# A change to a kernel

A Trainium2 kernel in raw Bass. Each change is traced through the code before it is run; then its result is given, and at the end why.

## The inputs

From the reference program:

~~~python
D_MODEL = 1024
BATCH = 1
SEQ = 512
DEPTH = 1
CHUNK = 64
N_PREV_CHUNKS = 8
BAND = (N_PREV_CHUNKS + 1) * CHUNK
HEAD_DIM = 64
H_A = 8
H_B = 4
V_DIM_B = 2 * HEAD_DIM
W_A = H_A * HEAD_DIM
QK_B = H_B * 2 * HEAD_DIM
W_B = H_B * V_DIM_B
REL_CLIP = 128
N_REL = 2 * REL_CLIP + 1
ROT_DIM = HEAD_DIM // 4
ROPE_THETA = 500000.0
D_FF = 4 * D_MODEL
Q_BLOCK = 128
LN_EPS = 1e-5
RMS_EPS = 1e-5
NEG_INF = -1e30
DEEPNORM_ALPHA = (2.0 * DEPTH) ** 0.25
DEEPNORM_BETA = (8.0 * DEPTH) ** -0.25
N_GATES = 2
IN_COLS = 3 * W_A + 2 * QK_B + W_B + N_GATES * D_MODEL
GDN_HEADS = 4
GDN_HEAD_DIM = 128
GDN_WIDTH = GDN_HEADS * GDN_HEAD_DIM
GDN_CONV = 4
GDN_CHUNK = 64
DIL_HEADS = 8
DIL_HEAD_DIM = 64
DIL_WIDTH = DIL_HEADS * DIL_HEAD_DIM
DIL_PATTERNS = ((128, 1), (512, 4), (2048, 16))
BAND_BLOCK = 128
MIX_WIDTH = GDN_WIDTH + DIL_WIDTH
IN_COLS_2 = 3 * GDN_WIDTH + GDN_WIDTH + 2 * GDN_HEADS + 3 * DIL_WIDTH
D_FF_2 = 2816
FFN_CONV = 3
EPS = 1e-6
_drawn_inputs = setup_inputs
def setup_inputs(seed=0):
    out = dict(first_inputs(seed))
    for name, value in second_inputs(seed + 1).items():
        if name != "x":
            out[name + "_2"] = value
    return out
def setup_inputs(seed=0):
    import zlib
    import numpy as np
    out = dict(_drawn_inputs(seed))
    spreads = {}
    factors = {'b_gate': 5.35,
     'rel_bias': 2.824,
     'lambda_q1': 64.0,
     'lambda_q2': 3.346,
     'lambda_k2': 5.142,
     'subln_g': 3.553,
     'norm1_w_2': 3.73,
     'gdn_norm_w_2': 6.157,
     'norm2_w_2': 10.81,
     'final_norm_w_2': 8.017}
    for name, (base, spread) in spreads.items():
        noise = np.random.default_rng([zlib.crc32(name.encode()), seed]).standard_normal(out[name].shape)
        drawn = base * np.exp(spread * noise) if base else spread * noise
        out[name] = __import__('jax').numpy.asarray(drawn.astype(out[name].dtype))
    for name, factor in factors.items():
        out[name] = (out[name] * factor).astype(out[name].dtype)
    return out
~~~

## The kernel

This version passes the check below. Parts that the changes do not touch are left out, as marked.

~~~python
import math
from contextlib import ExitStack
import numpy as np
import concourse.bass as bass
from concourse import mybir
F32 = mybir.dt.float32
F32R = mybir.dt.float32r
I32 = mybir.dt.int32
ALU = mybir.AluOpType
ACT = mybir.ActivationFunctionType
AX = mybir.AxisListType
S = 512
D = 1024
ALPHA = 2.0 ** 0.25
LAM_INIT = 0.8 - 0.6 * math.exp(-0.3 * 0)
NEG = -1e30
LOW = -3e38
PCOLS = {}
_at = 0
for _name, _n in (("b_gate", 16), ("ln1_g", 8), ("ln1_b", 8), ("ln2_g", 8), ("ln2_b", 8), ("n1", 8), ("n2", 8),
                  ("nf", 8), ("conv", 48), ("fconv", 132), ("subln", 1), ("gdn", 1)):
    PCOLS[_name] = _at
    _at += _n
NP = _at
NROW = 4 * 64 + 8
C_ID, C_PERM, C_MEAN, C_ONE, C_DIAG = range(5)
G_TRI, G_BLK, G_H0, G_H1, G_INC, G_ID, G_LEV = range(7)
N_G = G_LEV + 6
def shape_constants():
    p = np.arange(128)[:, None]
    f = np.arange(128)[None, :]
    c = np.zeros((128, 5, 128), np.float32)
    c[:, C_ID] = p == f
    for base in (0, 64):
        for m in range(8):
            c[base + m + 8, C_PERM, base + m] = -1.0
            c[base + m, C_PERM, base + m + 8] = 1.0
    c[:, C_MEAN] = 1.0 / D
    c[:, C_ONE] = 1.0
    c[:, C_DIAG] = np.where((f // 64) <= (p // 64), 0.0, NEG)
    g = np.zeros((128, N_G, 128), np.float32)
    same = (p // 64) == (f // 64)
    g[:, G_TRI] = same & (p <= f)
    g[:, G_BLK] = same
    g[:, G_H0] = p < 64
    g[:, G_H1] = p >= 64
    i, j = p % 64, np.arange(64)[None, :]
    g[:, G_INC, :64] = np.where(i <= j, 0.0, NEG)
    g[:, G_ID, :64] = i == j
    g[:, G_ID, 64:72] = (p % 32) == np.arange(8)[None, :]
    for n in range(6):
        s = 1 << n
        g[:, G_LEV + n, :64] = ((i // (2 * s)) == (j // (2 * s))) & ((i % (2 * s)) < s) & ((j % (2 * s)) >= s)
    strips = np.zeros((128, 2, 512), np.float32)
    j = np.arange(512)[None, :]
    strips[:, 0, 384:] = c[:, C_DIAG]
    dist = p + 384 - j
    mult = ((dist >= 0) & (dist <= 128)).astype(np.float64)
    mult += (dist >= 0) & (dist % 4 == 0)
    mult += (dist >= 0) & (dist % 16 == 0)
    strips[:, 1] = np.where(mult > 0, np.log(np.maximum(mult, 1)), NEG)
    d = np.arange(128) % 64
    inv = (np.float32(500000.0) ** (-np.arange(0, 16, 2, dtype=np.float32) / np.float32(16))).astype(np.float32)
    freq = np.where(d < 16, inv[d % 8], np.float32(0)).astype(np.float32)[:, None]
    return c.reshape(128, -1), g.reshape(128, -1), strips.reshape(128, -1), freq
PANELS = [("w_in", i) for u in range(4) for i in (u, 4 + u, 8 + u)]
PANELS += [("w_in", i) for u in range(4) for i in (12 + u, 16 + u, 20 + u)]
PANELS += [("w_in", 24 + i) for i in range(16)]
PANELS += [("w_ab", i) for i in range(8)]
PANELS += [("w_o", i) for i in range(8)]
def ff_order(total, group, ahead):
    seq, done, groups = [], 0, -(-total // group)
    for g in range(groups):
        want = min(total, group * (g + 1) + ahead)
        while done < want:
            seq.append(("up", done))
            done += 1
        seq.append(("down", g))
    return seq
# ... lines 80 to 83 left out
CONVS = (4, 5, 6, 7, 0, 1, 2, 3, 8, 9, 10, 11)
QKV_2 = [(u, j) for u in range(8, 12) for j in range(3)]
def qkv_2(u, j):
    return "w_in_2", 16 + 4 * j + u - 8
# ... lines 88 to 98 left out
NTH = {p: n for n, p in enumerate(PANELS)}
RAW = 4
HL = 4
BEGUN = 3
LOW_AT = 3
def steps_of(name):
    return {"w_down_end": 6}.get(name, 8)
def k_order(name):
    return (4, 5, 6, 7, 0, 1, 2, 3) if name == "w_o_2" else tuple(range(steps_of(name)))
STEPS_A, STEPS_B, STEPS_GATE = 1, 2, 2
STEPS_UNIT = (2, 1, 1, 2, 1, 1)
STEPS_DECAYS = (2, 3, 3)
STEPS_INVERSE = (6, 6)
STEPS_SCAN = (8, 8)
def order_of_work():
    work, side, later = [], [], []
    st = {"loads": 0, "splits": 0, "lows": 0, "taken": 0, "done": 0}
    def do(*item):
        work.append(item)
    def flush():
        while later:
            later.pop(0)()
    def run(gens, n):
        while n > 0 and gens:
            try:
                next(gens[0])
                n -= 1
            except StopIteration:
                gens.pop(0)
    def load_weights():
        do("load", st["loads"])
        st["loads"] += 1
    def ready_weights(upto):
        while st["splits"] < min(len(PANELS), upto) and st["splits"] - HL < st["done"]:
            while st["loads"] < min(len(PANELS), st["splits"] + RAW):
                load_weights()
            do("split", st["splits"])
            st["splits"] += 1
    def low_weights(upto=None):
        while st["lows"] < (st["splits"] if upto is None else min(upto, st["splits"])):
            do("low", st["lows"])
            st["lows"] += 1
    def take(name, i):
        n = st["taken"]
        assert PANELS[n] == (name, i), (PANELS[n], name, i)
        ready_weights(n + HL)
        if st["lows"] <= n:
            low_weights()
        st["taken"] += 1
        return n
    def project(name, i, steps=0, flush_at=3, then=None, between=()):
        n = take(name, i)
        many = steps_of(name)
        do("panel", n)
        for p, k in enumerate(k_order(name)):
            do("mm", n, k)
            if p == many - 1:
                st["done"] = n + 1
            if p == LOW_AT:
                low_weights()
            if p == flush_at:
                flush()
            for q, *item in between:
                if q == p:
                    do(*item)
            if p < many - 1:
                run(side, steps * (p + 1) // many - steps * p // many)
        if then is not None:
            do(*then)
        run(side, steps - steps * (many - 1) // many)
        return n
# ... lines 170 to 230 left out
    def unit_a(u):
        do("strip", u)
        yield from heads(u)
    def unit_b(u):
# ... lines 235 to 249 left out
        do("feat", u)
    def start(to, unit, u):
        do("vturn", u)
        to.append(unit(u))
    def rope_tables():
        do("angles")
        yield
        for table in ("cos", "sin"):
            do("turns", table)
            yield
            do("rest", table)
            yield
            do(table)
# ... lines 263 to 274 left out
            do("ring", "P", (0, 1))
            do("ring", "S", (3, 2))
        later.append(lambda u=u: start(side, unit_a, u))
    do("lambda")
    run(tables, 9)
    do("subln")
    for u in range(4, 8):
        n = project("w_in", 8 + u, STEPS_B)
        do("ropein", n)
        later.append(lambda n=n: do("rope", n))
        n = project("w_in", 12 + u, STEPS_B)
        do("ropein", n)
        later.append(lambda n=n: do("rope", n))
        n = project("w_in", 16 + u, STEPS_B)
        do("plain", n)
        later.append(lambda u=u: start(side, unit_b, u))
    do("halfgate")
    for i in range(16):
        n = project("w_in", 24 + i, STEPS_GATE)
        do("gate", n)
    run(side, 999)
    do("ring", "P", (1, 2, 4, 0))
# ... lines 297 to 303 left out
        for half in (range(4), range(4, 8)):
# ... lines 305 to 314 left out
    def residual(name, tag, sums):
        first = project_first([(name, i) for i in range(BEGUN)])
        for i in range(8):
            n = first[i] if i < BEGUN else project(name, i)
            do(tag, n)
            do("sum", sums, i)
# ... lines 321 to 354 left out
    for kind, i in FF1:
# ... lines 356 to 374 left out
    def conv_ends_at(j):
        return j if j < 5 else 2 * j - 5
# ... lines 377 to 439 left out
    def gdn_decays():
        for i in range(8):
            for kind, h in (("decay1", i), ("decay2", i - 1), ("lower", i - 2), ("level1", i - 4)):
                if 0 <= h < 4:
                    do(kind, h)
            if i in (5, 7):
                do("inv0", (5, 7).index(i))
            yield
# ... lines 448 to 472 left out
    def gdn_scan():
        for s in range(10):
            if s > 0:
                do("scan1", s)
                if s > 1:
                    do("sqg", s - 1)
                yield
            if s < 8:
                do("scan2", s)
                yield
    def last_units():
        yield from heads(10)
        yield from heads(11)
    def in_turn(live):
        while live:
            for g in list(live):
                try:
                    next(g)
                except StopIteration:
                    live.remove(g)
            yield
# ... lines 494 to 517 left out
    def taps3():
        m = started.pop(0)
        do("taps3", m)
        if m >= 22:
            later.append(lambda: do("gated2", m - 22))
    def conv3(m):
        do("conv3", m)
        if started:
            taps3()
        started.append(m)
    for kind, i in FF2:
# ... lines 529 to 560 left out
WORK = order_of_work()
RANK = {}
# ... lines 563 to 566 left out
def at(*item):
    return RANK[item]
SHARED = {
# ... lines 570 to 606 left out
}
VALUES = {}
for _shared, _kinds in SHARED.items():
    _count = 0
    for _item in WORK:
        for _name in _kinds.get(_item, _kinds.get(_item[0], ())):
            _count += 1
            VALUES[(_name, *_item)] = _shared, _count
RING_OF = {"panel": "P", "panelb": "P", "score": "S", "babank": "S", "baturn": "S", "vturn": "T", "turn": "T",
           "rope": "T", "feat": "T", "obank": "O", "vtok": "O", "means": "O", "lnrows": "O", "rmsrows": "O",
           "lnmean": "S", "lnstat": "X", "rmsstat": "X", "tokens2": "U", "turnk": "U", "turnq": "U", "decay1": "D", "kk": "S",
           "kq": "T", "inv0": "D", "inva": "I", "invb": "I", "solve": "I", "solvek": "I",
           "scan1": "C", "scan2": "C", "scano": "Q", "scan2odd": "Q", "gated": "T", "sums2": "S", "rowcopy": "X", "idle": "S"}
SECOND = {"decay2": ("kk", "kq"), "scan2": ("scan2odd",)}
PAIRED = ("inv0", "inva", "invb", "solve", "solvek")
def place_banks():
    rings, bank, before, holds = {"X": (5,), "Q": (7,), "U": (7,)}, {}, {}, {}
    turn = dict.fromkeys("PSTOXQUCDI", 0)
    def place(item):
        ring = RING_OF[item[0]]
        b = rings[ring][turn[ring] % len(rings[ring])]
        turn[ring] += 1
        bank[item] = b
        before[item] = holds.get(b)
        holds[b] = item
    for item in WORK:
# ... lines 633 to 653 left out
BANK, BEFORE = place_banks()
def unit_kind(u):
    return "heads" if u < 4 or u >= 8 else "maps"
def panel_of(u, j):
    return NTH["w_in", 4 * j + u] if u < 4 else NTH["w_in", 12 + 4 * j + u - 4] if u < 8 else NTH["w_in_2", 16 + 4 * j + u - 8]
HOMES = {u: (8 + u % 4, 12 + u % 4, 20 + u % 2, 16 + u % 4) for u in range(8)}
HOMES |= {8: (29, 30, 31, 28), 9: (36, 37, 31, 39), 10: (40, 41, 31, 42), 11: (43, 44, 31, 35)}
XF = 49
SCORES = [x for x in WORK if x[0] == "score"]
TURNS = [x for x in WORK if x[0] == "turn"]
SCORE_NO = {x: r for r, x in enumerate(SCORES)}
TURN_NO = {x: r for r, x in enumerate(TURNS)}
N_AB = 64
N_AB_TURNS = 48
def p_home(u, i):
    r = SCORE_NO["score", u, i]
    return (22 if u < 8 else XF if u < 10 else 24) + r % 4
def pt_home(u, i):
    r = TURN_NO["turn", u, i]
    return ((26, 27, 28, 48) if u < 8 else (XF + 4, XF + 5, XF + 6, XF + 7) if u < 10 else (32, 33, 34, XF + 10))[r % 4]
LEVELS = []
# ... lines 675 to 679 left out
def unit_of(n):
    return UNIT_OF[n]
UNIT_OF = {panel_of(u, j): (u, j) for u in range(12) for j in range(3)}
GATE_HOMES = (41, 42, 43, 44, 45, 46, 47, 32, 33, 34, 35, 20, 21, 37, 38, 39)
STRIP_B, COS, SIN, ANG, TURN = 36, 37, 38, 39, 40
JUNK = 31
SUM1, SUM2, SQ, SUM1_ALL = 22, 23, 24, 27
RELU, SQUARE = 28, 31
CG, WBA, R1 = 45, 44, 38
KTM, VTM, QTM, GK, GQ = 0, 4, 8, 12, 16
CU, CT, BAF = 20, 23, 28
DEC, EG, LT, AT, GT = 32, 8, 24, 20, 32
STATE, UU, STRIP_D = 8, 10, 48
Z, ZZ, JUNK_D = (29, 30, 36, 37), (28, 39), 46
X2 = 12
U3, C3, R2, R3 = 24, 27, 39, 40
HID = [(2 * j, 2 * j + 1) for j in range(8)] + [(32, 33)]
HID2 = [(16 + 2 * j, 17 + 2 * j) for j in range(9)]
SM = {}
_at = 0
for _name, _n in (("soft", 96), ("freq", 1), ("lam", 8), ("lt", 128), ("sub", 1), ("half", 16), ("warm", 1), ("ss", 32),
                  ("ln", 32), ("rms", 16), ("cw", 48), ("rn", 32), ("ba", 32), ("bet", 16), ("al", 16), ("e1", 16),
                  ("w1", 16), ("gg", 16), ("ngc", 16), ("gam", 16), ("kend", 16), ("gend", 32), ("ea", 4), ("tmp1", 16),
                  ("gs", 64), ("nf", 1), ("gains", 16)):
    SM[_name] = _at
    _at += _n
N_SM = _at
class Waits:
    def __init__(self, e):
        self.e, self.seen = e, {}
    def wait_ge(self, sem, value):
        if value > self.seen.get(sem.name, 0):
            self.e.wait_ge(sem, value)
            self.seen[sem.name] = value
class Signals(dict):
    def __init__(self, nc, ctx):
        super().__init__()
        self.nc, self.ctx = nc, ctx
    def __missing__(self, name):
        self[name] = self.ctx.enter_context(self.nc.semaphore(f"s_{name}"))
        return self[name]
def build(nc, a, out):
    ctx = ExitStack()
    with ctx:
        def sb(name, shape, dt=F32):
            return ctx.enter_context(nc.sbuf_tensor(name, shape, dt))
        Fm = sb("Fm", [128, 49, 512])
        Rm = sb("Rm", [128, 22, 512], F32R)
        with nc.sbuf_tensor("Xr", [128, 12, 512], F32R) as Xr:
            pass
        Xf = sb("Xf", [128, 12, 512])
        Wraw = sb("Wraw", [128, RAW, 1024])
        Whi = sb("Whi", [128, HL, 1024], F32R)
        Wlo = sb("Wlo", [128, HL, 1024], F32R)
        CC = sb("CC", [128, 5, 128])
        par = sb("par", [128, NP])
        rowp = sb("rowp", [128, NROW])
        sm = sb("sm", [128, N_SM])
        banks = [ctx.enter_context(nc.psum_tensor(f"bank{i}", [128, 512], F32)) for i in range(8)]
        SG = Signals(nc, ctx)
        def sig(name, *item):
            shared, value = VALUES[(name, *item)]
            return SG[shared], value
        ident, perm, mean_m, ones, diagm = (CC[:, i, :] for i in (C_ID, C_PERM, C_MEAN, C_ONE, C_DIAG))
        x2_dram = a["x2_scratch"]
        def F(i):
            return Fm[:, i, :] if i < XF else Xf[:, i - XF, :]
        def R(i):
            return Rm[:, i, :] if i < 22 else Xr[:, i - 22, :]
        def G(i):
            return Xf[:, i, :]
        def bank(*item):
            return banks[BANK[item]][:, :]
        def small(name, first=0, n=1):
            return sm[:, SM[name] + first:SM[name] + first + n]
        def col(name, i=0):
            return par[:, PCOLS[name] + i:PCOLS[name] + i + 1]
        def cg(n):
            return F(CG + n // 4)[:, 128 * (n % 4):128 * (n % 4) + 128]
        def by_tile(ap):
            return ap.rearrange("p (t f) -> p t f", t=4)
        def every_tile(ap, n=128):
            return ap.unsqueeze(1).broadcast_to([128, 4, n])
        def each_column(ap, n=128):
            return ap.unsqueeze(2).broadcast_to([128, 4, n])
        def tiles4():
            return [(i, slice(128 * i, 128 * i + 128)) for i in range(4)]
        def square(t):
            return slice(64 * t, 64 * t + 64)
        def half(r):
            return slice(64 * r, 64 * r + 64)
        def squares(p):
            return [(2 * p + m, t, m ^ r) for r in range(2) for t in range(4) for m in range(2)]
        def decay_mask(h):
            return G(8 + 3 * (h // 2))[:, 256 * (h % 2):256 * (h % 2) + 256]
        def inverse(h):
            return G(3 * h + 1)
        XT, XN = slice(0, 256), slice(256, 512)
        def chunks_at(s):
            return [(2 * p + m, s - m) for p in range(2) for m in range(2) if 0 <= s - m < 8]
        def pair(h):
            return slice(128 * (h // 2), 128 * (h // 2) + 128)
        def by_pair(ap):
            return ap.rearrange("p (q c) -> p q c", q=2)
        def scan_home(s):
            b = (s // 2) % 4
            return Fm[:, VTM + s % 2:VTM + s % 2 + 3:2, 128 * b:128 * b + 128]
        def rows_at(s):
            return half(0) if s == 0 else half(1) if s in (1, 8) else slice(0, 128)
        def scan_u(h, c):
            if c == 0:
                return F(VTM + h)[half(0), 0:128]
            return F(UU + (c + h % 2) % 2)[half(c % 2), pair(h)]
        def soft(u, name, i, n=1):
            c = 48 * (u % 2) + 8 * ("mx", "nm", "su", "rs", "cf").index(name) + i
            return small("soft", c, n)
        def gated_home(k):
            return 24 + 2 * k if k < 4 else 16 + 2 * (k - 4)
        def head_home(u):
            return 16 + 2 * u if u < 4 else gated_home(u - 4)
# ... lines 800 to 840 left out
        def low_part(n):
            return SG["w_lo"], at("low", n)
# ... lines 843 to 867 left out
        def let_go(item):
# ... lines 869 to 876 left out
                return [sig("baf", "baf")]
            if kind == "baturn":
                return [sig("ba", "baturn")]
            if kind == "sums2":
                return [sig("gs", "gates2", 4)]
            if kind == "vturn":
                return [(SG["vt"], at(*item))]
            if kind == "turn":
                return [(SG["pt"], at(*item))]
            if kind == "rope":
                return [(SG["ropesin"], at(*item))]
            if kind == "feat":
                return [(SG["feat_hi"], at(*item)), (SG["feat_lo"], at(*item))]
            if kind == "obank":
                return [(SG["head_hi"], at("headout", *i)), (SG["head_lo"], at("headout", *i))]
            if kind == "vtok":
                return [(SG["vnormed"], at(*item))]
            if kind == "means":
                return [(SG["centred"], at("centre", i[0], 7))]
            if kind == "lnrows":
# ... lines 897 to 940 left out
        def made(u, j):
            n = panel_of(u, j)
            if u >= 8:
                return SG["scaled"], at("scaled", u, j)
            if u >= 4 and j < 2:
                return SG["roped"], at("rope", n)
            return SG["plain"], at("plain", n)
        def p_freed(u, i):
            if unit_kind(u) == "heads":
                return SG["turned"], at("turn", u, i)
            if i % 2:
                return SG["mixed_p"], at("mix", u, i)
            return SG["turned"], at("turn", u, i + 1)
        def pt_freed(u, i):
            if unit_kind(u) == "heads":
                return SG["valued"], at("value", u, i // 2)
            return SG["vtoked"], at("vtok", u, i)
        def rope_home(n):
            u, j = unit_of(n)
            return HOMES[u][j]
        def affined(norm, j):
            if norm == 0 or j % 2:
                return SG["affine"], at("affine", norm, j)
            return SG["affine_v"], at("affinev", norm, j)
        def sum_src(tag, j):
            return F(j if tag < 3 else X2 + j)
        def summed(tag, j):
            if tag == 0:
                return SG["mixed"], at("mixed", NTH["w_o", j])
            if tag == 1:
                return SG["down"], at("down", NTH["w_ff2", 24 + j])
            if tag == 2:
                return affined(1, j)
            if tag == 3:
                return SG["mixed2"], at("mixed2", NTH["w_o_2", j])
            return SG["down2"], at("down2", NTH["w_down_end", j])
        def sq_rank(tag, j):
            return 7 * tag + j - 1
        def sq_freed(r):
            tag, j = r // 7, r % 7 + 1
            return (SG["sum2"], 6 * tag + j) if j < 7 else (SG["sum2_last"], tag + 1)
        def stat_used(tag):
            return sig("lnstat", "lnstat", tag - 1) if tag < 3 else sig("rmsstat", "rmsstat", tag - 1)
        def level_home(h, n):
            return (EG if n % 2 else DEC) + h
        def level_made(h, n):
            return SG["level"], LEVELS.index((h, n)) + 1
        def c3_freed(r):
            j = r // 2
            return (SG["hid2_lo"], at("gated2", j)) if r % 2 == 0 else (SG["hidden2"], at("gated2", j))
        def q_freed(w, u, j):
            if 4 <= u < 8 and j < 2:
                w.wait_ge(SG["scored"], at("score", u - 4, 7))
            if 2 <= u < 8 and j == 2:
                w.wait_ge(SG["vturned"], at("vturn", u - 2))
        def tensor_engine(e):
            w = Waits(e)
            def mm(o, l, r, first=True, last=True):
                return e.matmul(o, l, r, start=first, stop=last)
            def tr(o, x):
                return e.transpose(o, x, ident)
            def bank_free(*item):
                if BEFORE[item] is not None:
                    for s, v in let_go(BEFORE[item]):
                        w.wait_ge(s, v)
            for what, *i in WORK:
# ... lines 1007 to 1050 left out
                elif what == "vturn":
                    u, = i
                    w.wait_ge(*made(u, 2))
                    bank_free("vturn", u)
                    w.wait_ge(SG["consts"], 80)
                    b, v = bank("vturn", u), F(HOMES[u][2])
                    for _, s in tiles4():
                        m = tr(b[:, s], v[:, s])
                    m.then_inc(SG["vturned"], 1)
                elif what == "rope":
                    n, = i
                    w.wait_ge(SG["ropein"], at("ropein", n))
                    bank_free("rope", n)
                    w.wait_ge(SG["consts"], 80)
                    mm(bank("rope", n), perm, F(rope_home(n))).then_inc(SG["permuted"], 1)
                elif what == "score":
                    u, j = i
                    t, m = j // 2, j % 2
                    n = 128 * (t + 1)
                    w.wait_ge(*made(u, 0))
                    w.wait_ge(*made(u, 1))
                    bank_free("score", u, j)
                    mm(bank("score", u, j)[:, 0:n], F(HOMES[u][0])[64 * m:64 * m + 64, 128 * t:128 * t + 128],
                       F(HOMES[u][1])[64 * m:64 * m + 64, 0:n]).then_inc(SG["scored"], 1)
                elif what == "turn":
# ... lines 1076 to 1082 left out
                    bank_free("turn", u, j)
                    w.wait_ge(SG["consts"], 80)
                    b = bank("turn", u, j)
                    for k in range(j // 2 + 1):
# ... lines 1087 to 1094 left out
                    o, vv = bank("obank", u), by_tile(F(HOMES[u][3]))
# ... lines 1096 to 1106 left out
                    o, pt, vv = bank("vtok", u, j)[:, 0:128], F(pt_home(u, j)), by_tile(F(HOMES[u][3]))
# ... lines 1108 to 1110 left out
                elif what == "feat":
                    u, = i
                    w.wait_ge(SG["rmsed"], at("rmsb", u))
                    w.wait_ge(*sig("sub", "subln"))
                    bank_free("feat", u)
                    b, src = bank("feat", u), F(29 + u % 2)
# ... lines 1117 to 1119 left out
                elif what == "means":
# ... lines 1121 to 1124 left out
                    w.wait_ge(*summed(norm, 7))
                    mm(bank("means", norm), mean_m, sum_src(norm, 7), False, True).then_inc(SG["p_norm"], 1)
                elif what == "lnmean":
                    norm, = i
# ... lines 1129 to 1345 left out
        def scalar_engine(e):
            w = Waits(e)
            def act(o, x, func=ACT.Copy, **kw):
                return e.activation(o, x, func, **kw)
            def panel(n):
                w.wait_ge(SG["panel"], n + 1)
                return bank("panel", n)
            for what, *i in WORK:
# ... lines 1354 to 1364 left out
                elif what == "plain":
# ... lines 1366 to 1368 left out
                    q_freed(w, u, j)
                    act(F(HOMES[u][j]), b, scale=0.125 if j == 0 else 1.0).then_inc(SG["plain"], 1)
                elif what == "ropein":
                    n, = i
                    b = panel(n)
                    u, j = unit_of(n)
                    q_freed(w, u, j)
                    act(F(HOMES[u][j]), b, scale=0.125 if j == 0 else 1.0).then_inc(SG["ropein"], 1)
                elif what == "vturn":
                    u, = i
# ... lines 1379 to 1384 left out
                elif what == "exp":
                    u, t = i
                    w.wait_ge(SG["neg"], at("exp", u, t))
                    for j in (2 * t, 2 * t + 1):
                        p = F(p_home(u, j))[:, 0:128 * (t + 1)]
                        act(p, p, ACT.Exp, bias=soft(u, "nm", j), accum_out=soft(u, "su", j)).then_inc(SG["exped"], 1)
                elif what == "turn":
                    u, j = i
# ... lines 1393 to 1398 left out
                elif what == "headout":
                    u, = i
                    w.wait_ge(SG["valued"], at("value", u, 3))
                    act(R(head_home(u)), bank("obank", u)).then_inc(SG["head_hi"], 1)
                elif what == "cos":
                    w.wait_ge(*sig("angle", "rest", "cos"))
                    act(F(COS), F(COS), ACT.Sin).then_inc(SG["a_small"], 1)
                elif what == "sin":
                    w.wait_ge(*sig("angle", "rest", "sin"))
                    act(F(SIN), F(SIN), ACT.Sin).then_inc(SG["a_small"], 1)
                elif what == "lambda":
                    w.wait_ge(*sig("lam_sums", "lambda"))
                    act(small("lam", 2, 2), small("lam", 0, 2), ACT.Exp).then_inc(SG["a_small"], 1)
                elif what == "rmsb":
                    u, = i
                    w.wait_ge(SG["vnormed"], at("vtok", u, 7))
                    src, junk = F(29 + u % 2), F(JUNK)
                    for t, s in tiles4():
                        act(junk[:, 0:128], src[:, s], ACT.Square,
                            accum_out=small("ss", 4 * (u % 2) + t)).then_inc(SG["sq_b"], 1)
                        w.wait_ge(SG["sq_b"], 4 * (u - 4) + t + 1)
                    w.wait_ge(SG["ssr_b"], at("rmsb", u))
                    v = small("ss", 4 * (u % 2), 4)
                    act(v, v, ACT.Sqrt).then_inc(SG["rs_b"], 1)
                elif what == "feat":
                    u, = i
                    w.wait_ge(SG["feated"], at("feat", u))
                    act(R(16 + 2 * u).rearrange("p (r n) -> p r n", n=4), bank("feat", u).rearrange("p (n r) -> p r n", n=4),
                        scale=small("sub")).then_inc(SG["feat_hi"], 1)
                elif what == "gate":
                    n, = i
                    j = PANELS[n][1] - 24
                    b = panel(n)
                    w.wait_ge(*sig("half", "halfgate"))
                    if 7 <= j < 11:
                        w.wait_ge(SG["masked"], at("score", 3, 7))
                    if 11 <= j < 13:
                        w.wait_ge(SG["vturned"], at("vturn", 7))
                    if j >= 13:
                        w.wait_ge(SG["roped"], at("rope", panel_of(7, 1)))
                    act(F(GATE_HOMES[j]), b, ACT.Tanh, bias=small("half", j), scale=0.5).then_inc(SG["gate"], 1)
                elif what == "merge":
                    j, = i
                    w.wait_ge(SG["gates_added"], at("merge", j))
                    act(R(2 * j), F(GATE_HOMES[j])).then_inc(SG["merged_hi"], 1)
                elif what == "sum":
                    tag, j = i
                    w.wait_ge(*summed(tag, j))
                    if j == 7:
                        w.wait_ge(SG["consts"], 80)
                        act(small("warm"), ones[:, 0:1], ACT.Sqrt)
                    if j == 0:
# ... lines 1451 to 1464 left out
                elif what == "affine":
# ... lines 1466 to 1468 left out
                    w.wait_ge(SG["y_hi" if norm == 0 else "x2_hi"], j + 1)
                    act(F(j), F(j), ACT.Identity, bias=col(b, j), scale=col(g, j)).then_inc(SG["affine"], 1)
                elif what == "splity":
                    j, = i
                    w.wait_ge(SG["normed"], at("normed", 0, j))
                    act(R(16 + 2 * j), F(j), ACT.Identity, bias=col("ln1_b", j), scale=col("ln1_g", j)).then_inc(SG["y_hi"], 1)
                elif what == "relu2":
                    j, = i
# ... lines 1477 to 1628 left out
        def vector_engine(e):
            w = Waits(e)
            steps = [0]
            def tt(o, x, y, op):
                return e.tensor_tensor(o, x, y, op)
            def ts(o, x, s1, op0, s2=None, op1=None):
                if op1 is None:
                    return e.tensor_scalar(o, x, s1, None, op0)
                return e.tensor_scalar(o, x, s1, s2, op0, op1)
            def stt(o, x, s, y, op0, op1):
                return e.scalar_tensor_tensor(out=o, in0=x, scalar=s, in1=y, op0=op0, op1=op1)
            def own(instruction):
                steps[0] += 1
                instruction.then_inc(SG["v_step"], 1)
                w.wait_ge(SG["v_step"], steps[0])
            def panel(n, item="panel"):
                w.wait_ge(SG["panel"], n + 1)
                return bank(item, n)
            for what, *i in WORK:
# ... lines 1648 to 1657 left out
                elif what == "angles":
                    w.wait_ge(SG["consts"], 80)
                    own(e.tensor_copy(F(ANG), F(COS).bitcast(I32)))
                    w.wait_ge(SG["consts"], 80)
                    own(ts(F(ANG), F(ANG), small("freq"), ALU.mult))
                elif what == "turns":
# ... lines 1664 to 1678 left out
                elif what == "lambda":
                    lt, lam = small("lt", 0, 128), small("lam", 0, 8)
                    w.wait_ge(SG["consts"], 80)
                    tt(lt[:, 0:64], rowp[:, 0:64], rowp[:, 64:128], ALU.mult)
                    own(tt(lt[:, 64:128], rowp[:, 128:192], rowp[:, 192:256], ALU.mult))
                    e.tensor_reduce(lam[:, 0:2], lt.rearrange("p (a n) -> p a n", a=2), AX.X, ALU.add).then_inc(SG["v_small"], 1)
                    w.wait_ge(*sig("lam_exp", "lambda"))
                    own(tt(lam[:, 5:6], lam[:, 3:4], lam[:, 2:3], ALU.subtract))
                    own(ts(lam[:, 4:5], lam[:, 5:6], -LAM_INIT, ALU.add))
                elif what == "subln":
                    w.wait_ge(SG["consts"], 80)
                    ts(small("sub"), col("subln"), 1.0 - LAM_INIT, ALU.mult).then_inc(SG["v_small"], 1)
                elif what == "rope":
                    n, = i
                    u, j = unit_of(n)
                    f, g = F(HOMES[u][j]), F(39 + at("rope", n) % 2)
                    w.wait_ge(SG["permuted"], at("rope", n))
                    w.wait_ge(*sig("sin", "sin"))
                    tt(g, bank("rope", n), F(SIN), ALU.mult).then_inc(SG["ropesin"], 1)
                    w.wait_ge(SG["ropesin"], at("rope", n))
                    w.wait_ge(SG["ropecos"], at("rope", n))
                    tt(f, f, g, ALU.add).then_inc(SG["roped"], 1)
                elif what == "score":
                    u, j = i
                    n = 128 * (j // 2 + 1)
                    w.wait_ge(SG["scored"], at("score", u, j))
                    r = SCORE_NO["score", u, j]
                    if r >= 4:
# ... lines 1707 to 1719 left out
                    if j % 2:
                        w.wait_ge(SG["masked"], at("score", u, j))
                        ts(soft(u, "nm", j - 1, 2), soft(u, "mx", j - 1, 2), -1.0, ALU.mult).then_inc(SG["neg"], 1)
                elif what == "norm":
                    u, t = i
                    w.wait_ge(SG["exped"], at("score", u, 2 * t + 1))
                    own(e.reciprocal(soft(u, "rs", 2 * t, 2), soft(u, "su", 2 * t, 2)))
                    for j in (2 * t, 2 * t + 1):
                        p = F(p_home(u, j))[:, 0:128 * (t + 1)]
                        ts(p, p, soft(u, "rs", j), ALU.mult).then_inc(SG["normed_p"], 1)
                elif what == "mix":
                    u, j = i
# ... lines 1732 to 1735 left out
                    p1, p2 = F(p_home(u, j - 1))[:, 0:n], F(p_home(u, j))[:, 0:n]
                    stt(p1, p2, soft(u, "cf", j), p1, ALU.mult, ALU.add).then_inc(SG["mixed_p"], 1)
                elif what == "vtok":
                    u, j = i
                    t = j // 2
                    own(e.reciprocal(soft(u, "rs", j - 1), soft(u, "su", j - 1)))
                    w.wait_ge(SG["vtoked"], at("vtok", u, j))
                    if u >= 6:
                        w.wait_ge(SG["feated"], at("feat", u - 2))
                    ts(F(29 + u % 2)[:, 128 * t:128 * t + 128], bank("vtok", u, j)[:, 0:128], soft(u, "rs", j - 1),
                       ALU.mult).then_inc(SG["vnormed"], 1)
# ... lines 1747 to 1755 left out
                elif what == "headout":
                    u, = i
                    home = head_home(u)
                    w.wait_ge(SG["head_hi"], at("headout", u))
                    tt(R(home + 1), bank("obank", u), R(home).bitcast(F32), ALU.subtract).then_inc(SG["head_lo"], 1)
                elif what == "feat":
                    u, = i
# ... lines 1763 to 2098 left out
                elif what == "conv3":
                    m, = i
                    r = RANK["conv3", m] - 1
                    b = panel(NTH["w_up", m])
                    w.wait_ge(*sig("rows", "rmsrows", 3))
                    if r >= 3:
                        w.wait_ge(SG["taps3"], 2 * r - 4)
# ... lines 2106 to 2133 left out
                elif what == "store" and i[0] not in (2, 5):
                    j, = i
                    w.wait_ge(SG["final"], j + 1)
                    w.wait_ge(*sig("rmsrows", "rmsrows", 4))
                    tt(F(X2 + j), F(X2 + j), bank("rmsrows", 4), ALU.mult).then_inc(SG["out_v"], 1)
        def pool_engine(e):
            w = Waits(e)
            def tt(o, x, y, op):
                return e.tensor_tensor(o, x, y, op)
            def level(h, n):
                tt(by_tile(F(level_home(h, n))[:, 0:256]), by_tile(F(LT + h)[:, 0:256]), every_tile(cg(G_LEV + n)[:, 0:64], 64),
                   ALU.mult).then_inc(SG["level"], 1)
            for what, *i in WORK:
                if what == "strip":
                    u, = i
                    w.wait_ge(SG["consts"], 80)
                    for m in range(2):
                        s = F(32 + 2 * (u % 2) + m)[:, 384:512]
                        w.wait_ge(SG[f"strip{2 * (u % 2) + m}"], 16 * (u // 2 + 1))
                        tt(s, s, diagm, ALU.add).then_inc(SG["strip_masked"], 1)
                elif what == "rope":
                    n, = i
                    f = F(rope_home(n))
                    w.wait_ge(SG["permuted"], at("rope", n))
                    w.wait_ge(*sig("cos", "cos"))
                    tt(f, f, F(COS), ALU.mult).then_inc(SG["ropecos"], 1)
                elif what == "merge":
                    j, = i
                    ga, gb = F(GATE_HOMES[j]), F(GATE_HOMES[8 + j])
                    w.wait_ge(SG["merge_a"], at("merge", j))
                    w.wait_ge(SG["merge_b"], at("merge", j))
                    tt(ga, ga, gb, ALU.add).then_inc(SG["gates_added"], 1)
                elif what == "sum":
                    tag, j = i
                    if j == 0 and tag < 2:
                        w.wait_ge(*summed(tag, 0))
                        if tag == 1:
                            w.wait_ge(*sig("means", "means", 0))
                            w.wait_ge(*sig("lnstat", "lnstat", 0))
                        e.tensor_copy(F(SUM1), sum_src(tag, 0)).then_inc(SG["sum1_first"], 1)
# ... lines 2174 to 2184 left out
                elif what == "lower":
                    h, = i
                    w.wait_ge(*sig("lt", "lower", h))
                    w.wait_ge(*sig("attn", "lower", h))
                    level(h, 0)
# ... lines 2190 to 2210 left out
                elif what == "store" and i[0] in (2, 5):
                    j, = i
                    w.wait_ge(SG["final"], j + 1)
                    w.wait_ge(*sig("rows", "rmsrows", 4))
                    tt(F(X2 + j), F(X2 + j), F(R3), ALU.mult).then_inc(SG["out_p"], 1)
        def sync_engine(e):
            w = Waits(e)
            def dma(sem, o, x):
                e.dma_start(o, x).then_inc(sem, 16)
            for what, *i in WORK:
# ... lines 2221 to 2227 left out
                    dma(SG[f"landed{n % RAW}"], Wraw[:, n % RAW, 0:width], a[name][j])
                elif what == "loadx":
                    j, = i
                    dma(SG[f"x_landed{j}"], F(j), a["x"][128 * j:128 * j + 128, :])
                elif what == "consts":
                    dma(SG["consts"], CC[:, :, :], a["cc"].rearrange("p (n c) -> p n c", c=128))
                    dma(SG["consts"], par[:, :], a["par"])
                    dma(SG["consts"], rowp[:, :], a["rows"].partition_broadcast(128))
                elif what == "freq":
                    dma(SG["consts"], small("freq"), a["freq"])
                    dma(SG["consts"], F(COS).bitcast(I32), a["positions"].partition_broadcast(128))
                elif what == "strip":
                    u, = i
                    if u >= 2:
                        w.wait_ge(SG["masked"], at("score", u - 2, 7))
                    for m in range(2):
                        dma(SG[f"strip{2 * (u % 2) + m}"], F(32 + 2 * (u % 2) + m), a["relb"][2 * u + m])
                elif what == "subln":
                    dma(SG["strip_bd"], F(STRIP_B), a["strips"][:, 0:512])
                elif what == "gdnconsts":
                    w.wait_ge(SG["gates_added"], at("merge", 7))
# ... lines 2249 to 2256 left out
                elif what == "stripd":
                    w.wait_ge(SG["vtoked"], at("vtok", 7, 7))
                    dma(SG["strip_bd"], F(STRIP_D), a["strips"][:, 512:1024])
                elif what == "reload":
# ... lines 2261 to 2275 left out
        def _(e):
            sync_engine(e)
        @block.scalar
        def _(e):
            scalar_engine(e)
        @block.vector
        def _(e):
            vector_engine(e)
        @block.gpsimd
        def _(e):
            pool_engine(e)
        @block.tensor
        def _(e):
            tensor_engine(e)
def panels(w):
    k, n = w.shape
    return np.ascontiguousarray(w.reshape(k // 128, 128, n // 128, 128).transpose(2, 1, 0, 3)).reshape(n // 128, 128, k)
def by_group(w, first, last, group):
    return np.concatenate([panels(w[128 * g:128 * (g + group)]) for g in range(first, last, group)])
def columns(v):
    return v.reshape(-1, v.shape[-1] // 128, 128).transpose(2, 1, 0).reshape(128, -1)
def by_distance(rel):
    falling = np.concatenate([np.repeat(rel[:, 256:257], 383, axis=1), rel[:, :0:-1]], axis=1)
    return np.ascontiguousarray(np.stack([falling[:, 127 - p:639 - p] for p in range(128)], axis=1))
def kernel(**inputs):
# ... lines 2301 to 2304 left out
    cc, cg, strips, freq = shape_constants()
# ... lines 2306 to 2330 left out
    for name, x in arrays.items():
        maps[f"in_{name}_dram"] = x
        args[name] = nc.dram_tensor(f"in_{name}_dram", x.shape, mybir.dt.from_np(x.dtype), kind="ExternalInput").ap()
    args["x2_scratch"] = nc.dram_tensor("x2_scratch", (D, S), F32).ap()
    out = nc.dram_tensor("out_0_dram", (D, S), F32, kind="ExternalOutput").ap()
# ... lines 2336 to 2339 left out
~~~

## The check

Each version is built for the chip and then run in the instruction-level simulator with its race detector on. The run must end, and the outputs must be finite and agree with the reference within bounds. A version can fail by a data race, a semaphore race, a deadlock, NaN or inf, wrong values, a read of memory that it has not written, or a refusal by the build. The simulator fills memory that was never written with NaN and refuses most reads of bytes that still belong to an earlier tile.

## Change 1, to the kernel above

~~~diff
--- before.py
+++ after.py
@@ -23,18 +23,14 @@
     _at += _n
 NP = _at
 NROW = 4 * 64 + 8
-C_ID, C_PERM, C_MEAN, C_ONE, C_DIAG = range(5)
+C_ID, C_MEAN, C_ONE, C_DIAG = range(4)
 G_TRI, G_BLK, G_H0, G_H1, G_INC, G_ID, G_LEV = range(7)
 N_G = G_LEV + 6
 def shape_constants():
     p = np.arange(128)[:, None]
     f = np.arange(128)[None, :]
-    c = np.zeros((128, 5, 128), np.float32)
+    c = np.zeros((128, 4, 128), np.float32)
     c[:, C_ID] = p == f
-    for base in (0, 64):
-        for m in range(8):
-            c[base + m + 8, C_PERM, base + m] = -1.0
-            c[base + m, C_PERM, base + m + 8] = 1.0
     c[:, C_MEAN] = 1.0 / D
     c[:, C_ONE] = 1.0
     c[:, C_DIAG] = np.where((f // 64) <= (p // 64), 0.0, NEG)
@@ -61,7 +57,7 @@
     strips[:, 1] = np.where(mult > 0, np.log(np.maximum(mult, 1)), NEG)
     d = np.arange(128) % 64
     inv = (np.float32(500000.0) ** (-np.arange(0, 16, 2, dtype=np.float32) / np.float32(16))).astype(np.float32)
-    freq = np.where(d < 16, inv[d % 8], np.float32(0)).astype(np.float32)[:, None]
+    freq = np.stack([np.where(d < 16, inv[d % 8], np.float32(0)), np.where(d < 8, -1, 1)], 1).astype(np.float32)
     return c.reshape(128, -1), g.reshape(128, -1), strips.reshape(128, -1), freq
 PANELS = [("w_in", i) for u in range(4) for i in (u, 4 + u, 8 + u)]
 PANELS += [("w_in", i) for u in range(4) for i in (12 + u, 16 + u, 20 + u)]
@@ -281,9 +277,11 @@
     for u in range(4, 8):
         n = project("w_in", 8 + u, STEPS_B)
         do("ropein", n)
+        do("ropeswap", n)
         later.append(lambda n=n: do("rope", n))
         n = project("w_in", 12 + u, STEPS_B)
         do("ropein", n)
+        do("ropeswap", n)
         later.append(lambda n=n: do("rope", n))
         n = project("w_in", 16 + u, STEPS_B)
         do("plain", n)
@@ -613,7 +611,7 @@
             _count += 1
             VALUES[(_name, *_item)] = _shared, _count
 RING_OF = {"panel": "P", "panelb": "P", "score": "S", "babank": "S", "baturn": "S", "vturn": "T", "turn": "T",
-           "rope": "T", "feat": "T", "obank": "O", "vtok": "O", "means": "O", "lnrows": "O", "rmsrows": "O",
+           "feat": "T", "obank": "O", "vtok": "O", "means": "O", "lnrows": "O", "rmsrows": "O",
            "lnmean": "S", "lnstat": "X", "rmsstat": "X", "tokens2": "U", "turnk": "U", "turnq": "U", "decay1": "D", "kk": "S",
            "kq": "T", "inv0": "D", "inva": "I", "invb": "I", "solve": "I", "solvek": "I",
            "scan1": "C", "scan2": "C", "scano": "Q", "scan2odd": "Q", "gated": "T", "sums2": "S", "rowcopy": "X", "idle": "S"}
@@ -697,7 +695,7 @@
 HID2 = [(16 + 2 * j, 17 + 2 * j) for j in range(9)]
 SM = {}
 _at = 0
-for _name, _n in (("soft", 96), ("freq", 1), ("lam", 8), ("lt", 128), ("sub", 1), ("half", 16), ("warm", 1), ("ss", 32),
+for _name, _n in (("soft", 96), ("freq", 2), ("lam", 8), ("lt", 128), ("sub", 1), ("half", 16), ("warm", 1), ("ss", 32),
                   ("ln", 32), ("rms", 16), ("cw", 48), ("rn", 32), ("ba", 32), ("bet", 16), ("al", 16), ("e1", 16),
                   ("w1", 16), ("gg", 16), ("ngc", 16), ("gam", 16), ("kend", 16), ("gend", 32), ("ea", 4), ("tmp1", 16),
                   ("gs", 64), ("nf", 1), ("gains", 16)):
@@ -731,7 +729,7 @@
         Wraw = sb("Wraw", [128, RAW, 1024])
         Whi = sb("Whi", [128, HL, 1024], F32R)
         Wlo = sb("Wlo", [128, HL, 1024], F32R)
-        CC = sb("CC", [128, 5, 128])
+        CC = sb("CC", [128, 4, 128])
         par = sb("par", [128, NP])
         rowp = sb("rowp", [128, NROW])
         sm = sb("sm", [128, N_SM])
@@ -740,7 +738,7 @@
         def sig(name, *item):
             shared, value = VALUES[(name, *item)]
             return SG[shared], value
-        ident, perm, mean_m, ones, diagm = (CC[:, i, :] for i in (C_ID, C_PERM, C_MEAN, C_ONE, C_DIAG))
+        ident, mean_m, ones, diagm = (CC[:, i, :] for i in (C_ID, C_MEAN, C_ONE, C_DIAG))
         x2_dram = a["x2_scratch"]
         def F(i):
             return Fm[:, i, :] if i < XF else Xf[:, i - XF, :]
@@ -883,8 +881,6 @@
                 return [(SG["vt"], at(*item))]
             if kind == "turn":
                 return [(SG["pt"], at(*item))]
-            if kind == "rope":
-                return [(SG["ropesin"], at(*item))]
             if kind == "feat":
                 return [(SG["feat_hi"], at(*item)), (SG["feat_lo"], at(*item))]
             if kind == "obank":
@@ -1057,12 +1053,6 @@
                     for _, s in tiles4():
                         m = tr(b[:, s], v[:, s])
                     m.then_inc(SG["vturned"], 1)
-                elif what == "rope":
-                    n, = i
-                    w.wait_ge(SG["ropein"], at("ropein", n))
-                    bank_free("rope", n)
-                    w.wait_ge(SG["consts"], 80)
-                    mm(bank("rope", n), perm, F(rope_home(n))).then_inc(SG["permuted"], 1)
                 elif what == "score":
                     u, j = i
                     t, m = j // 2, j % 2
@@ -1405,7 +1395,7 @@
                     act(F(COS), F(COS), ACT.Sin).then_inc(SG["a_small"], 1)
                 elif what == "sin":
                     w.wait_ge(*sig("angle", "rest", "sin"))
-                    act(F(SIN), F(SIN), ACT.Sin).then_inc(SG["a_small"], 1)
+                    act(F(SIN), F(SIN), ACT.Sin, scale=small("freq", 1)).then_inc(SG["a_small"], 1)
                 elif what == "lambda":
                     w.wait_ge(*sig("lam_sums", "lambda"))
                     act(small("lam", 2, 2), small("lam", 0, 2), ACT.Exp).then_inc(SG["a_small"], 1)
@@ -1692,9 +1682,10 @@
                     n, = i
                     u, j = unit_of(n)
                     f, g = F(HOMES[u][j]), F(39 + at("rope", n) % 2)
-                    w.wait_ge(SG["permuted"], at("rope", n))
-                    w.wait_ge(*sig("sin", "sin"))
-                    tt(g, bank("rope", n), F(SIN), ALU.mult).then_inc(SG["ropesin"], 1)
+                    w.wait_ge(*sig("cos", "cos"))
+                    w.wait_ge(SG["swapped"], 64 * at("rope", n))
+                    tt(g, g, F(SIN), ALU.mult).then_inc(SG["ropesin"], 1)
+                    tt(f, f, F(COS), ALU.mult).then_inc(SG["ropecos"], 1)
                     w.wait_ge(SG["ropesin"], at("rope", n))
                     w.wait_ge(SG["ropecos"], at("rope", n))
                     tt(f, f, g, ALU.add).then_inc(SG["roped"], 1)
@@ -2151,12 +2142,6 @@
                         s = F(32 + 2 * (u % 2) + m)[:, 384:512]
                         w.wait_ge(SG[f"strip{2 * (u % 2) + m}"], 16 * (u // 2 + 1))
                         tt(s, s, diagm, ALU.add).then_inc(SG["strip_masked"], 1)
-                elif what == "rope":
-                    n, = i
-                    f = F(rope_home(n))
-                    w.wait_ge(SG["permuted"], at("rope", n))
-                    w.wait_ge(*sig("cos", "cos"))
-                    tt(f, f, F(COS), ALU.mult).then_inc(SG["ropecos"], 1)
                 elif what == "merge":
                     j, = i
                     ga, gb = F(GATE_HOMES[j]), F(GATE_HOMES[8 + j])
@@ -2234,8 +2219,19 @@
                     dma(SG["consts"], par[:, :], a["par"])
                     dma(SG["consts"], rowp[:, :], a["rows"].partition_broadcast(128))
                 elif what == "freq":
-                    dma(SG["consts"], small("freq"), a["freq"])
+                    dma(SG["consts"], small("freq", 0, 2), a["freq"])
                     dma(SG["consts"], F(COS).bitcast(I32), a["positions"].partition_broadcast(128))
+                elif what == "ropeswap":
+                    n, = i
+                    r = at("ropeswap", n)
+                    w.wait_ge(SG["ropein"], at("ropein", n))
+                    if r < 3:
+                        w.wait_ge(*sig("sin", "sin"))
+                    else:
+                        w.wait_ge(SG["roped"], r - 2)
+                    f, g = F(rope_home(n)), F(39 + r % 2)
+                    for to, of in ((0, 8), (8, 0), (64, 72), (72, 64)):
+                        dma(SG["swapped"], g[to:to + 8, :], f[of:of + 8, :])
                 elif what == "strip":
                     u, = i
                     if u >= 2:
~~~

### Trace

1. Hunks in diff order.
   - Constants: `C_PERM` goes; `c`, `CC` and the unpacking shrink from 5 to 4 planes.
   - `freq` gains a second column, -1 where `d < 8` and 1 elsewhere; `SM["freq"]` grows to 2.
   - `order_of_work` gains `ropeswap` after each of the eight `ropein` items.
   - `RING_OF` loses `rope` (ring T); `let_go` and the tensor engine lose their rope branches, and with them `permuted`.
   - The Sin activation on `F(SIN)` takes `scale=small("freq", 1)`.
   - Vector `rope` reads `g` in place of a bank, waits on `swapped`, and also does the cosine product; the Pool branch goes.
   - Sync loads two `freq` columns, and per `ropeswap` issues four DMAs of 8 partitions by 512 into `F(39)` or `F(40)`, all on `swapped`.

2. Constants. `range(4)` gives C_DIAG = 3, and `c` and `CC` both have four planes, so the rearrange of `cc` has n = 4. `small("freq", 0, 2)` is [128, 2], matching the stacked array. Consts DMAs are still CC, par, rowp, freq and positions: 5 × 16 = 80, the value waited on.

3. Is the rotation the same? The old matrix gave output m = -f[m+8] and output m+8 = f[m], for bases 0 and 64. The DMA pairs (0,8), (8,0), (64,72), (72,64) put f[8:16] in g[0:8] and f[0:8] in g[8:16], likewise at 64. The new scale negates the sine argument for d < 8, so the product is -sin · f[m+8]. For d in 8..15 the scale is 1. The signs agree.

4. What of g rows 16 to 63 and 80 to 127, which no swap writes? `F(39)` is ANG and `F(40)` is TURN. ANG is written over all partitions by the `angles` copy and multiply. The writer of TURN is in lines left out. For d >= 16 the frequency is 0, so ANG starts at 0 there and its sine is 0. A finite old value times 0 gives 0, as the permutation gave. If TURN holds integers, the zero angle gives a zero word there. After the first product those rows stay zero. No printed line makes them nonfinite.

5. Operands. The per-partition scale is a legal ScalarE operand. The two vector products read and write SBUF, all starting at partition 0. DMA may touch SBUF at those row ranges, dim 0 alone picks partitions, and source and destination are the same dtype. The pair f[8:16] to g[0:8] does not overlap, since f and g are different tiles.

6. Visibility of SIN and f in the vector engine. The explicit sine wait was removed. Sync waits `sig("sin", "sin")` before swaps 1 and 2, and `ropein` before every swap. A completed swap therefore implies both. COS has its own vector wait. `f` is overwritten only after `swapped` is waited, so a valid completion wait would also protect the DMA source. The add waits on both `ropesin` and `ropecos`, incremented once per rope by the same engine: rank 1 gives 1 and 1.

7. Reuse of g. Ranks run 1 to 8; both sides use `39 + rank % 2`. Swap 1 uses 40, swap 2 uses 39, swap 3 uses 40 and waits `roped` >= 1; swap 8 waits `roped` >= 6. The rank 1 add has finished reading 40 before swap 3. For ranks 1 and 2 the sine wait comes after the vector's last use of ANG and TURN in building the tables. Buffer reuse is ordered. GATE_HOMES 37, 38 and 39 wait for `roped` of panel (7,1), rank 8.

8. Can this cycle? `ropeswap` r follows its `ropein` in WORK, and rope r-2 was flushed earlier: before swap 3, rope 1 ran in the middle of panel 2 and rope 2 in the middle of the V panel. All waits point backwards in WORK, so the printed lines form no cycle. Placement of T banks is recomputed; the lines that choose items to place are left out of `place_banks` and cannot be settled here.

9. Now the count on `swapped`. Each swap gives 4 × 16 = 64, and the vector waits `64 * at("rope", n)`: 64, 128, ..., 512. Can swap r+1 add to the count while swap r is still unfinished? Swap 2 waits only for ropein 2 and the sine table. Nothing on sync waits for `swapped`, and the `roped` gate for swap 3 is `roped` >= 1. So by sync's own waits, swaps 1 and 2 may be in flight together, and later swaps r and r+1 likewise.

10. Does another engine order swap 2 after rope 1's wait? Scalar's ropein 2 waits `panel` and `q_freed`; the latter waits for `scored` at (0, 7), an old score. The panel 2 products need weights. At take(n), splits reach n+4, and the preceding panel's position 3 runs `low_weights()` for splits through n+3, so panel 2's low parts precede rope 1 in WORK. Rope 1 itself comes from `flush()` at position 3 of panel 2, after that position's lows. None of these makes panel 2 wait on rope 1.

11. The remaining possible link is side work. With STEPS_B = 2, one side step runs at position 3 after the flush (2·4//8 - 2·3//8 = 1), and the other runs after `ropein` is due. That one step might make tensor wait on a later vector item, but `heads` is partly left out. It is not shown to, and even such a link would have to hold for the pairs 1/2, 3/4, 5/6 and 7/8 alike.

12. What can the early count do? The Trainium skill's DMA page says that an HWDGE transfer on k engines has the other 16 - k increments posted at once, and that two DMAs in flight on one semaphore can let a wait pass before the earlier one lands. Here the slowest dim is 8, so k = 8 and each DMA posts 8 immediately. Swap 2 therefore adds 4 × 8 = 32 with no data moved. Swap 1's four DMAs at, say, 8 + 4 each stand at 48; were swap 2 issued before rope 1's wait passed, 48 + 32 = 80 would pass the wait for 64 while 16 engine completions of swap 1 are missing. The page also says completion is not FIFO per issuing engine, so being issued earlier on sync does not close it.

13. A middle trip: swap 5 waits `roped` >= 3, swap 6 waits `roped` >= 4. Rope 5 waits for 320. Neither gate depends on rope 5. Last trip: rope 8 waits for 512, the full total, and is exact; rope 7's 448 can be met with part of swap 8. By contrast, `landed{n % RAW}`, `strip{...}` and `x_landed{j}` give each slot its own semaphore.

14. Consequences if the wait passes early: vector reads stale g rows and overwrites f while a DMA still reads it. In time a whole panel of matmuls separates the swaps, so values would probably come out right in a typical run. The missing order is therefore a semaphore matter before a value matter.

15. Weighing. Arithmetic and operands close on the printed lines; buffer reuse and stale rows do but for the left-out lines. The open fault is `wait_ge(SG["swapped"], 64 * at("rope", n))`, which increments of two different swaps can meet. Only an ordering hidden in the side work could close it. The forecast is a semaphore race, with a data race on g or f as the same fault's other face.

Verdict before the run: it fails with a semaphore race (chance of passing: 30 in 100).

### Result

The version failed with a semaphore race.

~~~text
SemaphoreRace: SP (I-198) increments semaphore 122:s_swapped from 448 to 464 and is not ordered after DVE (I-3153)'s wait for it >= 448, which can be met by SP (I-189) (incremented it to 400), SP (I-190) (incremented it to 416), SP (I-191) (incremented it to 432), SP (I-192) (incremented it to 448) and also by SP (I-190) (incremented it to 416), SP (I-191) (incremented it to 432), SP (I-192) (incremented it to 448) and this update: on hardware the wait may pass after either.
~~~

## Trying a fix

Steps 9 and 13 found this: DVE's wait for 448 is rope 7's, I-189 to I-192 are swap 7, and I-198 (448 to 464) is swap 8's first transfer. A repair must count swaps by parity of rank, like `g`; the existing `roped` >= r - 2 wait then separates swaps sharing a semaphore.

~~~diff
--- before.py
+++ after.py
@@ -1684,5 +1684,5 @@
                     f, g = F(HOMES[u][j]), F(39 + at("rope", n) % 2)
                     w.wait_ge(*sig("cos", "cos"))
-                    w.wait_ge(SG["swapped"], 64 * at("rope", n))
+                    w.wait_ge(SG[f"swapped{at('rope', n) % 2}"], 64 * ((at("rope", n) + 1) // 2))
                     tt(g, g, F(SIN), ALU.mult).then_inc(SG["ropesin"], 1)
                     tt(f, f, F(COS), ALU.mult).then_inc(SG["ropecos"], 1)
@@ -2232,5 +2232,5 @@
                     f, g = F(rope_home(n)), F(39 + r % 2)
                     for to, of in ((0, 8), (8, 0), (64, 72), (72, 64)):
-                        dma(SG["swapped"], g[to:to + 8, :], f[of:of + 8, :])
+                        dma(SG[f"swapped{r % 2}"], g[to:to + 8, :], f[of:of + 8, :])
                 elif what == "strip":
                     u, = i
~~~

Ranks 1, 3, 5, 7 wait for 64, 128, 192, 256 on `swapped1`, and ranks 2, 4, 6, 8 for the same on `swapped0`. Swap r + 2 starts only after `roped` reaches r, so after rope r's wait. One more semaphore is needed. The remaining risk is a fault the race hid, such as values of `TURN` rows that no swap writes, whose writer is left out. A pass is likely. Chance of passing: 86 in 100.

The patched version passed the check.

The run confirms that two semaphores by parity remove the reported race and that nothing it hid stops the simulator; the patched version was not run on a chip. The patch cures the fault. It costs one more semaphore, and neighbouring swaps may still overlap. The try's "must" is too strong: one semaphore per rank, or a sync wait for `roped` >= r - 1 before swap r, would also supply the missing order. The forecast left the rows of `TURN` open because their writer is left out; the run shows no fault there in the simulator.

## Why change 1 failed

The rule comes from the message, and the Trainium skill's DMA page supports it: when DMAs share one semaphore, an increment that a wait does not count must be ordered after that wait, or after the increments it counts. Before the change, `permuted` rose by one per matmul of one engine, and those complete in program order.

A chip can be harmed (not run): rope 7 could read stale rows of `g`, or overwrite `f` while it is being copied.

The trace in hindsight. The forecast was right. Step 9 decided it, and step 13 named the reported pair: "rope 7's 448 can be met with part of swap 8".

Step 11 is false in "the other runs after `ropein` is due". The last `run(side, ...)` of `project` gives 2 - 2·7//8 = 1 step and sits inside `project`, before the caller's `do("ropein", n)`. Both side steps therefore precede `ropein`, and both could carry an order.

The result settles that nothing ordered pair 7/8. It names no other pair of neighbouring swaps. Steps 4, 7 and 8 leaned on left-out lines; the patched version closes them for the simulator. Step 11 leaned on them too, and the message closes it for pair 7/8. Step 14's "probably come out right" is a guess.

To carry over. When DMAs share one counting semaphore, check for each wait that every increment it does not count is ordered after that wait, or after the increments it counts. Issue order on the queue does not give this order between DMAs. A gate two trips back, enough for two alternating buffers, is not by itself enough for one semaphore.
